# A change to a kernel

A Trainium2 kernel in Tile. Each change is traced through the code before it is run; then its result is given, and at the end why.

## The inputs

From the reference program:

~~~python
D_MODEL = 1024
BATCH = 1
SEQ = 256
DEPTH = 1
GRID_W = 64
CTX_LEN = 256
N_DIR = 2
CONV_K = 5
CHUNK = 64
EPS = 1e-6
FFN_RES = 0.5
D_FF = 2816
GDN_HEADS = 8
GDN_DK = 128
GDN_DV = 128
GDN_QK = GDN_HEADS * GDN_DK
GDN_V = GDN_HEADS * GDN_DV
MB_INNER = 2 * D_MODEL
MB_HEADDIM = 64
MB_HEADS = MB_INNER // MB_HEADDIM
MB_GROUPS = 2
MB_HPG = MB_HEADS // MB_GROUPS
MB_STATE = 128
MB_XBC = MB_INNER + 2 * MB_GROUPS * MB_STATE
IN_SIZES = (2 * GDN_QK + GDN_V, GDN_V, N_DIR * GDN_HEADS, N_DIR * GDN_HEADS, MB_INNER, MB_XBC, N_DIR * MB_HEADS, 2 * D_MODEL)
D_IN = 2 * GDN_QK + 2 * GDN_V + 2 * N_DIR * GDN_HEADS + MB_INNER + MB_XBC + N_DIR * MB_HEADS + 2 * D_MODEL
kernel_name = "hybrid_gdn_ssd_macaron_prefix"
_first_inputs = setup_inputs
_narrow_inputs = setup_inputs
~~~

The reference program's inputs, by name, type and shape:

~~~text
x: float32 [1, 256, 1024]
c: float32 [1, 1024]
ctx: float32 [1, 256, 1024]
c_ctx: float32 [1024]
w_ada: float32 [1, 1024, 9216]
b_ada: float32 [1, 9216]
norm_g: float32 [1, 3, 1024]
ffn_w_gu: float32 [1, 2, 1024, 5632]
ffn_w_down: float32 [1, 2, 2816, 1024]
w_in: float32 [1, 1024, 10848]
gdn_conv_w: float32 [1, 5, 3072]
gdn_A_log: float32 [1, 2, 8]
gdn_dt_bias: float32 [1, 2, 8]
gdn_norm_g: float32 [1, 128]
mb_conv_w: float32 [1, 5, 2560]
mb_conv_b: float32 [1, 2560]
mb_A_log: float32 [1, 2, 32]
mb_dt_bias: float32 [1, 2, 32]
mb_D: float32 [1, 32]
mb_norm_g: float32 [1, 2048]
w_branch_gdn: float32 [1, 1024, 1024]
w_branch_mb: float32 [1, 2048, 1024]
w_out: float32 [1, 1024, 1024]
final_g: float32 [1024]
~~~

## The kernel

This version passes the check below. Parts that the changes do not touch are left out, as marked.

~~~python
from contextlib import ExitStack
import concourse.bass as bass
import concourse.tile as tile
from concourse import mybir
F32 = mybir.dt.float32
F32R = mybir.dt.float32r
AF = mybir.ActivationFunctionType
ALU = mybir.AluOpType
AX = mybir.AxisListType
PSUM = bass.MemoryType.PSUM
DRAM = bass.MemoryType.DRAM
P = 128
D = 1024
KD = 8
NL = 256
NT = 512
FF = 2816
MF = 22
EPS = 1e-6
TF = (2, 3, 0, 1)
TB = (3, 2, 1, 0)
S4 = 16
BANKS = dict(mm=2, tr=1, ch=2, sd=1, mg=2)
NRAW, NHI, NLO = 3, 3, 3
TAGS = dict(tA=4, tS=3, tL=2, tM=2, tZ=2)
T4 = 2
NCV = 2
POOLC = lambda t, s: s == 1
ZLO = ("pool",)
PLAN = """9/block_decay 10/k9 5/elim 13/dts 19/g5 20/v2 g10 v7 13/chain_start m0 s0 m1 s1 m2 m3 22/q9 B_part x17 lat_h C_part
    30/zB5 zA9 g17 chain_out 13/s2 s3 15/ssd_pre h40 50/y0 51/gdn_out 52/y1 70/mb_out"""
NG = 5
GQ = 0
SSE = "gvg"
EST = ("t4", "tt")
XDT = "c4"
YOT = "tS"
XWT = "tA"
SSX = "vvvv"
SSY = "vv"
ZK = ()
ZV = 9
L2T = ('ch', 'tr')
GRT = ('c4', 'tt')
BG = (3, 0, 3)
WLO = ("dve", "dve")
TC_KW = dict(schedule_with_timeline_sim=True)
CHUNKS = ((8, 8, 4, 2), (6, 6, 6, 4))
PASSES = (((0, 8), (8, 8), (16, 4), (20, 2)), ((0, 6), (6, 6), (12, 6), (18, 4)))
SQE = "gvgv"
NF = 3
KLO = ("pool", "pool")
KSP = 4
NQ = 0
KCV = ("tt", 4)
PGT = ("sd",)
L2B = ("tr",)
KL = ("pool",)
GL = ("dve",)
MDE = "gv"
ADA_PE = [(0, 0), (1, 0), (2, 0)]
ADA_G = [(1, 1), (3, 0), (4, 1), (5, 0), (6, 1), (7, 0)]
def body(tc, I, out, dbg=None):
    nc = tc.nc
    with ExitStack() as ctx:
        Kernel(tc, ctx, I, out, dbg).run()
class Ks:
    def __init__(self, kern, nk, n, name, dt=F32R, lazy=False, tag="s4"):
        w = min(nk, 1024 // n)
        self.new = lambda: (kern.s4 if tag == "s4" else kern.tt)([P, w, n], name, dt)
        self.t = [None if lazy else self.new() for _ in range(-(-nk // w))]
        self.w = w
    def __getitem__(self, k):
        if self.t[k // self.w] is None:
            self.t[k // self.w] = self.new()
        return self.t[k // self.w][:, k % self.w]
class Packed:
    def __init__(self, t):
        self.t = t
    def __getitem__(self, k):
        j = k // 2
        return self.t[j // 2 * 2][:, k % 2, NL * (j % 2):NL * (j % 2) + NL]
class Ring:
    def __init__(self, kern, nslots, name, tag="s4"):
        if tag == "s4":
            t = [kern.s4([P, 2, 512], f"{name}{i}") for i in range(nslots)]
        else:
            t = [kern.tp.tile([P, 2, 512], F32, tag=tag, bufs=nslots, name=f"{name}{i}") for i in range(nslots)]
        self.b = [x[:, j] for x in t for j in range(2)]
        self.i = 0
    def __call__(self, shape=None):
        a = self.b[self.i % len(self.b)]
        self.i += 1
        if shape is None:
            return a
        if len(shape) == 2:
            return a[:, 0:shape[1]]
        return a[:, 0:shape[1] * shape[2]].rearrange("p (a b) -> p a b", a=shape[1])
class Kernel:
    def __init__(self, tc, ctx, I, out, dbg):
        self.tc, self.nc, self.I, self.out = tc, tc.nc, I, out
        self.dbg = dbg or (lambda name, ap: None)
        pool = lambda name, bufs=1, **kw: ctx.enter_context(tc.tile_pool(name=name, bufs=bufs, **kw))
# ... lines 104 to 113 left out
    def const(self, shape, name, dt=F32):
        return self.cp.tile(shape, dt, name=name)
    def load_const(self, name, shape, bcast=False):
        t = self.const(shape, name)
        src = self.I[name]
        self.nc.scalar.dma_start(t, src.to_broadcast(shape) if bcast else src)
        return t
    def s4(self, shape, name, dt=F32):
        return self.sp.tile(shape, dt, tag="s4", bufs=S4, name=name)
    def prio(self, p):
        self.tc.cur_priority = 1000000 * p
    def t4(self, shape, name, dt=F32, bufs=3):
        return self.tp.tile(shape, dt, tag="t4", bufs=T4, name=name)
    def t2(self, shape, name, dt=F32, tag="tA"):
        return self.tp.tile(shape, dt, tag=tag, bufs=TAGS[tag], name=name)
    def mmp(self, shape=(P, 512), name="acc"):
        return self.pm.tile(list(shape), F32, tag="mm", bufs=BANKS["mm"], name=name)
    def mm4(self, i, shape=(P, 512), name="acc"):
        return self.mmp(shape, name) if i % 4 < 2 else self.smp(shape, name, "mg")
    def smp(self, shape=(P, 512), name="psx", tag="tr"):
        return self.ps.tile(list(shape), F32, tag=tag, bufs=BANKS[tag], name=name)
    def unit(self, src, eng="dve", ahead=True, slots=None):
        nc = self.nc
        n = src.shape[-1]
        keep, self.tc.cur_priority = self.tc.cur_priority, self.wprio if ahead else self.tc.cur_priority
        raw = self.raw([P, n], "raw")
        (nc.gpsimd if eng == "pool" and GQ else nc.sync).dma_start(raw, src)
        if slots:
            hi, lo = slots([P, n], "whk", F32R), slots([P, n], "wlk", F32R)
        else:
            hi = self.wp.tile([P, n], F32R, tag="whi", bufs=NHI, name="whi")
            lo = self.wp.tile([P, n], F32R, tag="wlo", bufs=NLO, name="wlo")
        nc.scalar.copy(hi, raw)
        eng = nc.gpsimd if eng == "pool" else nc.vector
        eng.tensor_tensor(lo, raw, hi.bitcast(F32), op=ALU.subtract)
        if ahead:
# ... lines 150 to 152 left out
    def raw(self, shape, name):
        return self.wp.tile(shape, F32, tag="raw", bufs=NRAW, name=name)
    def mm3(self, acc, wh, wl, xh, xl, start, stop):
        mm = self.nc.tensor.matmul
        mm(acc, wh, xh, start=start, stop=False)
        mm(acc, wh, xl, start=False, stop=False)
        mm(acc, wl, xh, start=False, stop=stop)
    def run(self):
        self.prio(1)
        self.setup()
        h = self.norm_h(0, NT, self.ada_first())
        self.ffn(0, h, NT, self.ada_rest())
        self.mixer(self.norm_h(1, NT))
        self.ffn(1, self.norm_h(2, NL), NL, None)
        self.final()
    def setup(self):
        nc, I = self.nc, self.I
# ... lines 170 to 193 left out
        def tri(name, op, sign):
            t = self.const([P, P], name)
            nc.gpsimd.affine_select(out=t, in_=ones, pattern=[[-sign, P]], base=0, channel_multiplier=sign,
                                    compare_op=op, fill=0.0)
            return t
        self.ident = tri("ident", ALU.is_equal, 1)
# ... lines 200 to 202 left out
    def ada_col(self, w, s, out, pool=False):
        if pool:
            pr = self.t4([P, D], "adap")
            self.nc.gpsimd.tensor_tensor(pr, w, self.cs[s], op=ALU.mult)
            self.nc.scalar.activation(pr, pr, AF.Copy, accum_out=out)
            return
        self.nc.vector.tensor_tensor_reduce(
            out=self.junk, in0=w, in1=self.cs[s], scale=1.0, scalar=0.0,
            op0=ALU.mult, op1=ALU.add, accum_out=out)
    def ada_first(self):
        nc, V = self.nc, self.nc.vector
# ... lines 214 to 217 left out
        def load():
            k = len(loads)
            if k < KD:
                loads.append(Ks(self, 2, D, "wada", F32))
                for c in range(2):
                    nc.sync.dma_start(loads[k][c], self.I["wada01"][k, c])
# ... lines 224 to 249 left out
        def gen():
            for t in range(16, 72):
                w = self.raw([P, D], "wadat")
                nc.sync.dma_start(w, self.I["wadaT"][t - 16])
                for s in range(2 if t < 40 else 1):
                    self.ada_col(w, s, self.ada[s][:, t:t + 1], POOLC(t, s))
                if t in (23, 39, 47, 71):
                    lo = {23: 16, 39: 24, 47: 40, 71: 48}[t]
                    for s in range(2 if t < 40 else 1):
                        a = self.ada[s][:, lo:t + 1]
                        nc.vector.tensor_tensor(a, a, self.b_ada[:, lo:t + 1], op=ALU.add)
                yield
        return gen()
    def rsqrt(self, out, in_, scale, eps):
        self.nc.vector.tensor_scalar(out=out, in0=in_, scalar1=scale, scalar2=eps, op0=ALU.mult, op1=ALU.add)
        mh = self.mhalf
        if len(out.shape) == 3:
            mh = mh.rearrange("p (a o) -> p a o", o=1)
        self.nc.gpsimd.tensor_tensor(out, out, mh.to_broadcast(list(out.shape)), op=ALU.pow)
# ... lines 269 to 304 left out
        pr = self.smp([P, nt * P], "psr", tag)
# ... lines 306 to 308 left out
    def mod_cols(self, i, n):
        ns = n // NL
        sc = self.const([P, KD, ns], f"sc{i}")
        sh = self.const([P, KD, ns], f"sh{i}")
        for s in range(ns):
            a = self.ada[s]
            self.nc.vector.scalar_tensor_tensor(out=sc[:, :, s], in0=a[:, 24 * i + 8:24 * i + 16], scalar=1.0,
                                                in1=self.norm_g[:, i], op0=ALU.add, op1=ALU.mult)
            self.nc.vector.tensor_copy(sh[:, :, s], a[:, 24 * i:24 * i + 8])
        for k in range(KD):
            yield sc[:, k], sh[:, k]
# ... lines 320 to 343 left out
    def all_h(self, gen):
        for hH, hL, k, cols in gen:
            pass
        return hH, hL
    def ffn(self, i, hg_, n, bg):
        nc, I = self.nc, self.I
# ... lines 350 to 366 left out
        for ch in CHUNKS[i]:
# ... lines 368 to 397 left out
            for k0, nk in ((k0, nk) for k0, nk in PASSES[i] if m0 <= k0 < m0 + ch):
                units = {}
                for grp in ([(1,), (0,)] if nk == 2 else [tuple(range(len(streams)))]):
                    g0, g1 = NL * grp[0], NL * grp[-1] + NL
                    for t in range(8 * nk):
# ... lines 403 to 409 left out
                        if k == 0:
                            acc = self.mm4(self.na, [P, g1 - g0])
                            self.na += 1
                        sl = slice((t % 8) * P, (t % 8) * P + P)
                        a = k0 - m0 + k
                        self.mm3(acc, wh[:, sl], wl[:, sl], aH[a][:, g0:g1], aL[a][:, g0:g1], k == 0, k == nk - 1)
# ... lines 416 to 424 left out
    def final(self):
        nc = self.nc
        fg = self.load_const("final_g", [P, KD])
        r = self.rstd_rows((0,), "rstdf")
        for k in range(KD):
            nc.scalar.activation(self.x[0][k], self.x[0][k], AF.Copy, scale=fg[:, k:k + 1])
        for j in range(4):
            y = self.t2([P, 2, NL], "y")
            nc.vector.tensor_tensor(y, self.x[0].t[j // 2][:, 2 * (j % 2):2 * (j % 2) + 2],
                                    r.rearrange("p (o n) -> p o n", o=1).to_broadcast([P, 2, NL]), op=ALU.mult)
            (nc.sync, nc.scalar)[j % 2].dma_start(self.out[:, 2 * j:2 * j + 2], y)
    def proj(self, name, u, hH, hL, n, lo="pool"):
        wh, wl = self.unit(self.I[name][u], lo)
        acc = self.mmp([P, n])
        for k in range(KD):
            sl = slice(k * P, k * P + P)
            self.mm3(acc, wh[:, sl], wl[:, sl], hH[k][:, 0:n], hL[k][:, 0:n], k == 0, k == KD - 1)
        return acc
    def conv_silu(self, acc, n, cw, outt=None, bias=None, cv=None):
        nc = self.nc
        R = n // 64
# ... lines 446 to 464 left out
    def mixer(self, hg):
        nc, I = self.nc, self.I
        wu = [self.abd_unit()] + [self.unit(I["wk"][h], KLO[h], slots=(self.c4, self.t4)[h]) for h in range(2)]
        accs = [self.mmp([96, NT]), self.mmp(), self.smp(name="acc", tag="mg")]
        late = []
        for hH, hL, k, cols in hg:
            for i, ((wh, wl), a) in enumerate(zip(wu, accs)):
                w = a.shape[0]
                sl = slice(k * w, k * w + w)
                arg = (a[:, cols], wh[:, sl], wl[:, sl], hH[k][:, cols], hL[k][:, cols], k == 0, k == KD - 1)
                if cols.start == 0 and k >= KSP:
# ... lines 476 to 481 left out
        self.xsd = self.dp.tile([P, KD, NL], F32, name="xsd")
# ... lines 483 to 490 left out
        G = dict(k=k, g=g, zB=zB, zA=zA, v=self.values(), x=self.xs_gen(), q=self.q_gen(), h=self.ssd_all())
        T = {}
# ... lines 493 to 507 left out
            else:
                getattr(self, a)()
        for q in G.values():
            assert next(q, 0) == 0
        self.prio(80)
    def mix_setup(self):
        nc, V = self.nc, self.nc.vector
        self.ncb = self.ne = 0
        self.cbuf = [self.const([P, 8, 68], f"cbuf{i}") for i in range(2)]
        for b in self.cbuf:
            nc.gpsimd.memset(b, 0.0)
        self.cwg = self.load_const("cwg", [P, 24, 5])
        self.cwm = self.load_const("cwm", [P, 20, 5])
        self.cbias = self.load_const("cbm", [P, 20])
        for t in (self.cwg, self.cwm, self.cbias):
            V.tensor_scalar(out=t, in0=t, scalar1=0.5, scalar2=None, op0=ALU.mult)
        self.mbd = self.load_const("mbD", [P, 32], True)
        self.mbg = self.load_const("mbg", [P, 16])
        self.sgn = self.load_const("sgn", [P, 1])
        self.gng = self.load_const("gng", [P, 1])
        V.tensor_scalar(out=self.gng, in0=self.gng, scalar1=0.5, scalar2=None, op0=ALU.mult)
        dt = lambda shape, name: self.dp.tile(shape, F32, name=name)
        self.gsd = dt([64, P], "gsd")
        self.asd = dt([P, P], "asd")
        self.ksc = dt([4, P, 8, P], "ksc")
        self.kTsc = dt([4, P, 8, P], "kTsc")
        self.vsc = dt([4, P, 8, P], "vsc")
        self.xsc = dt([4, P, 2048], "xsc")
        self.gsc = dt([16, P, NL], "gsc")
        self.zAsc = dt([8, P, NL], "zAsc")
        self.zsc = dt([2, 4, P, 512], "zsc")
        self.Gsd = dt([8, 4, P, P], "Gsd")
        self.Tsd = dt([P, 2, 32, 32], "Tsd")
    def abd_unit(self):
        nc = self.nc
        keep, self.tc.cur_priority = self.tc.cur_priority, self.wprio
        raw = self.raw([P, KD * 96], "rawabd")
        nc.sync.dma_start(raw, self.I["wabd"])
        wh = self.wp.tile([P, KD * 96], F32R, tag="whi", bufs=NHI, name="whabd")
        nc.scalar.copy(wh, raw)
        wl = self.wp.tile([P, KD * 96], F32R, tag="wlo", bufs=NLO, name="wlabd")
        nc.gpsimd.tensor_tensor(wl, raw, wh.bitcast(F32), op=ALU.subtract)
        self.wprio = self.tc.cur_priority
        self.tc.cur_priority = keep
        return wh, wl
    def softplus(self, sp, e, z2, x):
        nc, V = self.nc, self.nc.vector
        V.tensor_scalar(out=e, in0=x, scalar1=-1.0, scalar2=None, op0=ALU.mult)
        V.tensor_tensor(e, e, x, op=ALU.min)
        nc.scalar.activation(e, e, AF.Exp)
        V.tensor_scalar(out=sp, in0=e, scalar1=2.0, scalar2=None, op0=ALU.add)
        V.reciprocal(sp, sp)
        V.tensor_tensor(e, e, sp, op=ALU.mult)
        V.tensor_tensor(z2, e, e, op=ALU.mult)
        V.tensor_scalar(out=sp, in0=z2, scalar1=1.0 / 17, scalar2=None, op0=ALU.mult)
        for q in (15, 13, 11, 9, 7, 5, 3):
            V.scalar_tensor_tensor(out=sp, in0=sp, scalar=1.0 / q, in1=z2, op0=ALU.add, op1=ALU.mult)
        V.scalar_tensor_tensor(out=sp, in0=sp, scalar=1.0, in1=e, op0=ALU.add, op1=ALU.mult)
        V.tensor_scalar(out=x, in0=x, scalar1=0.0, scalar2=None, op0=ALU.max)
        V.scalar_tensor_tensor(out=sp, in0=sp, scalar=2.0, in1=x, op0=ALU.mult, op1=ALU.add)
    def abdt(self, acc):
        nc, V, I = self.nc, self.nc.vector, self.I
        C = self.const
        mm = nc.tensor.matmul
        ct = self.t2([96, NT], "abdc", tag="tM")
        nc.scalar.copy(ct, acc)
        pab = self.smp([P, 4, 96], "pab", "sd")
        for t in range(4):
            nc.tensor.transpose(pab[:, t], ct[:, t * P:t * P + P], self.ident[0:96, 0:96])
        ab = self.t2([P, 96], "abias", tag="tS")
        nc.scalar.dma_start(ab, I["abias"].to_broadcast([P, 96]))
        alog = self.alog = C([P, 80], "alogs")
        al = self.t2([P, 80], "alog", tag="tS")
        nc.scalar.dma_start(al, I["alog"].to_broadcast([P, 80]))
        ab3 = ab.rearrange("p (o c) -> p o c", o=1)
        xab = self.t2([P, 4, 32], "xab", tag="tS")
        V.tensor_tensor(xab, pab[:, :, 0:32], ab3[:, :, 0:32].to_broadcast([P, 4, 32]), op=ALU.add)
        xdt = self.xdt = C([P, 4, 64], "dt")
        V.tensor_tensor(xdt, pab[:, :, 32:96], ab3[:, :, 32:96].to_broadcast([P, 4, 64]), op=ALU.add)
        nc.scalar.activation(alog, al, AF.Exp)
        V.tensor_scalar(out=alog, in0=alog, scalar1=-1.0, scalar2=None, op0=ALU.mult)
        gb = self.t2([P, 4, 64], "gb", tag="tL")
        gc = gb[:, 0].rearrange("p (t u) -> p t u", t=4)
        nbt = self.nbt = C([P, 4, 16], "nbt")
        bt = self.bt = C([P, 4, 16], "bt")
        nc.scalar.activation(bt, xab[:, :, 16:32], AF.Exp, scale=-1.0)
        sp = self.t2([P, 4, 16], "spa", tag="tM")
        self.softplus(sp, C([P, 4, 16], "spe"), C([P, 4, 16], "spz"), xab[:, :, 0:16])
        g = C([P, 4, 16], "g16")
        V.tensor_tensor(g, sp, alog[:, 0:16].rearrange("p (o c) -> p o c", o=1).to_broadcast([P, 4, 16]), op=ALU.mult)
        V.tensor_scalar(out=bt, in0=bt, scalar1=1.0, scalar2=None, op0=ALU.add)
        V.reciprocal(bt, bt)
        V.tensor_scalar(out=nbt, in0=bt, scalar1=-1.0, scalar2=None, op0=ALU.mult)
        for i in (2, 3):
            V.tensor_copy(gb[:, i].rearrange("p (t u) -> p t u", t=4), nbt)
        pc = self.smp([P, 2, 4, 16], "pcs", "mg")
        for d, tri in enumerate((self.UT, self.LT)):
            mm(pc[:, 0, :, 8 * d:8 * d + 8], tri, g[:, :, 8 * d:8 * d + 8], start=True, stop=True)
        mm(pc[:, 1], self.ones, g, start=True, stop=True)
        V.tensor_copy(gc, pc[:, 0])
        V.tensor_copy(gb[:, 1], gb[:, 0])
        pr = self.smp([P, 2, P], "prow", "mg")
        for i in range(2):
            nc.tensor.transpose(pr[:, i], gb[:, 2 * i:2 * i + 2].rearrange("p a b -> p (a b)"), self.ident)
        rows = self.t2([64, P], "rows", tag="tL")
        nc.scalar.copy(rows, pr[0:64, 0])
        nc.scalar.dma_start(self.gsd, rows)
        self.gn, self.nb = C([P, 64], "gn"), C([P, 64], "nb")
        for hb in range(2):
            hs = slice(hb * 64, hb * 64 + 64)
            V.tensor_scalar(out=self.gn[hs], in0=pr[hs, 0, hs], scalar1=self.sgn[hs], scalar2=None, op0=ALU.mult)
            V.tensor_copy(self.nb[hs], pr[hs, 1, hs])
        self.gcA = C([P, 4, 16], "gcA")
        V.tensor_copy(self.gcA, gc)
        gc = self.gcA
        ngc = self.ngc = C([P, 4, 16], "ngc")
        V.tensor_scalar(out=ngc, in0=gc, scalar1=-1.0, scalar2=None, op0=ALU.mult)
        neg = self.neg = C([P, 4, 16], "neg")
        nc.scalar.activation(neg, gc, AF.Exp)
        V.tensor_scalar(out=neg, in0=neg, scalar1=-1.0, scalar2=None, op0=ALU.mult)
        wk = self.wk = C([P, 4, 16], "wk")
        V.tensor_tensor(wk, pc[:, 1], gc, op=ALU.subtract)
        nc.scalar.activation(wk, wk, AF.Exp)
        V.tensor_tensor(wk[:, :, 8:16], wk[:, :, 8:16], bt[:, :, 8:16], op=ALU.mult)
        egt = self.egt = C([P, 4, 16], "egt")
        nc.scalar.activation(egt, pc[:, 1], AF.Exp)
    def dts(self):
        nc, V = self.nc, self.nc.vector
        C = self.const
        mm = nc.tensor.matmul
        x = self.t2([P, 4, 64], "dtx", tag="tZ")
        e = self.t2([P, 4, 64], "dte", tag="tZ")
        z2 = self.t2([P, 4, 64], "dtz", tag="tL")
        V.tensor_copy(x, self.xdt)
        dt = self.dt = self.xdt
        self.softplus(dt, e, z2, x)
        g = self.t2([P, 4, 64], "dtg", tag="tL")
        V.tensor_tensor(g, dt, self.alog[:, 16:80].rearrange("p (o c) -> p o c", o=1).to_broadcast([P, 4, 64]), op=ALU.mult)
        pc = self.smp([P, 2, 4, 64], "pcd", "mg")
        for d, tri in enumerate((self.UT, self.LT)):
            mm(pc[:, 0, :, 32 * d:32 * d + 32], tri, g[:, :, 32 * d:32 * d + 32], start=True, stop=True)
        mm(pc[:, 1], self.ones, g, start=True, stop=True)
        gc = self.gc = C([P, 4, 64], "gc")
        V.tensor_copy(gc, pc[:, 0])
        gt = self.gt = C([P, 4, 64], "gt")
        V.tensor_copy(gt, pc[:, 1])
        pr = self.smp([P, P], "prow", "mg")
        nc.tensor.transpose(pr, gc[:, 0:2].rearrange("p t c -> p (t c)"), self.ident)
        rw = self.t2([P, P], "rows_a", tag="tL")
        nc.scalar.copy(rw, pr)
        nc.scalar.dma_start(self.asd, rw)
    def l2(self, src, n, dst, scale, eps, tags=("tr", "tr"), buf=None):
        nc, V = self.nc, self.nc.vector
        nt = n // P
        pv = self.smp([P, nt, P], "l2t", tags[0])
        for t in range(nt):
            nc.tensor.transpose(pv[:, t], src[:, t * P:t * P + P], self.ident)
        sq = buf([P, nt, P]) if buf else self.t2([P, nt, P], "l2q")
        nc.scalar.activation(sq, pv, AF.Square)
        r = self.tp.tile([P, nt], F32, tag="l2r", bufs=2, name="l2r")
        V.tensor_reduce(out=r, in_=sq, op=ALU.add, axis=AX.X)
        self.rsqrt(r, r, scale, eps)
        tok = self.t2([P, nt, P], "l2n")
        V.tensor_tensor(tok, pv, r.rearrange("p (t o) -> p t o", o=1).to_broadcast([P, nt, P]), op=ALU.mult)
        pb = self.smp([P, n], "l2b", tags[1])
        for t in range(nt):
            nc.tensor.transpose(pb[:, t * P:t * P + P], tok[:, t], self.ident)
        nc.scalar.copy(dst, pb)
        return tok
    def keys(self, accs):
        nc = self.nc
        N = self.N = self.n8([P, 2, 32, 32], "N")
        cv = Ring(self, KCV[1], "kcv", KCV[0])
        kb = Ring(self, 3, "kb", "ring")
        for h in range(8):
            acc = accs[h] if h < len(accs) else self.proj("wk", h, self.hH, self.hL, NT, KL[h % len(KL)])
            s = self.conv_silu(acc, NT, self.cwg[:, 8 + h], cv=cv)
            kT = self.t2([P, NT], "kT", tag="tS")
            tok = self.l2(s, NT, kT, 1.0, EPS, ("ch", L2B[h % len(L2B)]), kb)
            nc.scalar.dma_start(self.kTsc[:, :, h].rearrange("t p c -> p t c"), kT.rearrange("p (t c) -> p t c", t=4))
            nc.scalar.dma_start(self.ksc[:, :, h].rearrange("t p c -> p t c"), tok)
            pg = self.smp([P, 4, P], "pg", PGT[h % len(PGT)])
            for t in range(4):
                ts = slice(t * P, t * P + P)
                nc.tensor.matmul(pg[:, t], kT[:, ts], kT[:, ts], start=True, stop=True)
            G = kb([P, 4, P])
            nc.scalar.copy(G, pg)
            nc.sync.dma_start(self.Gsd[h].rearrange("t r c -> r t c"), G)
            for hb in range(2):
                for sb in range(2):
                    hs = slice(hb * 64 + sb * 32, hb * 64 + sb * 32 + 32)
                    for d in range(2):
                        r = hb * 64 + 8 * d + h
                        (nc.sync, nc.scalar)[NQ * d].dma_start(N[r:hb * 64 + 64:16, sb], self.Gsd[h, :, hs, hs])
            yield
    def block_decay(self):
        nc, G = self.nc, self.nc.gpsimd
        gn, nb = self.gn, self.nb
        self.D = []
        for sb in range(2):
            D = self.c4([P, 32, 32], "D")
            row, col = self.bc(gn[:, 32 * sb:32 * sb + 32], 32, 32), self.rep(gn[:, 32 * sb:32 * sb + 32], 32)
            G.tensor_tensor(D, row, col, op=ALU.subtract)
            G.affine_select(out=D, in_=D, pattern=[[1, 32], [-1, 32]], base=0, channel_multiplier=0,
                            compare_op=ALU.is_gt, fill=-1e30)
            nc.scalar.activation(D, D, AF.Exp)
            G.tensor_tensor(D, D, self.bc(nb[:, 32 * sb:32 * sb + 32], 32, 32), op=ALU.mult)
            self.D.append(D)
    def decay(self, t, d):
        nc = self.nc
        gr = self.c4([P, 8, P], "gr")
        src = self.gsd[16 * t + 8 * d:16 * t + 8 * d + 8].rearrange("(o h) p -> o h p", o=1)
        nc.sync.dma_start(gr, src.to_broadcast([P, 8, P]))
        E = self.c4([P, 8, P], "E")
        s = -1 if d == 0 else 1
        nc.gpsimd.affine_select(out=E, in_=gr, pattern=[[0, 8], [-s, P]], base=0, channel_multiplier=s,
                                compare_op=ALU.is_ge, fill=-1e30)
        for h in range(8):
# ... lines 726 to 728 left out
    def tt(self, shape, name, dt=F32):
        return self.tp.tile(shape, dt, tag="tt", bufs=4, name=name)
    def kt(self, shape, name):
        return self.tp.tile(shape, F32, tag="kt", bufs=2, name=name)
    def c4(self, shape, name, dt=F32):
        return self.tp.tile(shape, dt, tag="c4", bufs=2, name=name)
    @staticmethod
    def bc(ap, n, w):
        return ap.rearrange("p (h o) -> p h o", o=1).to_broadcast([ap.shape[0], n, w])
    @staticmethod
    def rep(ap, n):
        return ap.rearrange("p (o c) -> p o c", o=1).to_broadcast([ap.shape[0], n, ap.shape[1]])
    def n8(self, shape, name):
        return self.sp.tile(shape, F32, tag="n8", bufs=1, name=name)
    def elim(self):
        nc, V, N = self.nc, self.nc.vector, self.N
        for sb in range(2):
            V.tensor_tensor(N[:, sb], N[:, sb], self.D[sb], op=ALU.mult)
        for k in range(1, 31):
            nr = 31 - k
# ... lines 749 to 752 left out
            V.tensor_tensor(o, o, tmp, op=ALU.add)
        for sb in range(2):
            V.memset(N[:, sb].rearrange("p r c -> p (r c)")[:, 0:1024:33], 1.0)
        nc.sync.dma_start(self.Tsd, N)
    def tok_major(self, s, dst, name):
        nc = self.nc
        pv = self.smp([P, 4, P], "ptm")
        for t in range(4):
            nc.tensor.transpose(pv[:, t], s[:, t * P:t * P + P], self.ident)
        xt = self.t2([P, 4, P], name)
        nc.scalar.copy(xt, pv)
        nc.scalar.dma_start(dst, xt)
    def values(self):
        for h in range(8):
            acc = self.proj("wv", h, self.hH, self.hL, NT)
            s = self.conv_silu(acc, NT, self.cwg[:, 16 + h])
            self.tok_major(s, self.vsc[:, :, h].rearrange("t p c -> p t c"), "vt")
            yield
    def lat_h(self):
        nc = self.nc
        for i, X in enumerate((self.hH, self.hL)):
            for j in (0, 2):
                dst, src = X.t[j][:, :, NL:NT], X.t[j + 1].bitcast(F32)[:, :, 0:NL]
                if i:
                    nc.vector.tensor_copy(dst, src)
                else:
                    nc.scalar.copy(dst, src)
        self.hH, self.hL = Packed(self.hH.t), Packed(self.hL.t)
    def q_gen(self):
        qT = self.qT = Ks(self, 8, NL, "qT", F32)
        for h in range(8):
            acc = self.proj("wq", h, self.hH, self.hL, NL)
            s = self.conv_silu(acc, NL, self.cwg[:, h])
            self.l2(s, NL, qT[h], 128.0, 128.0 * EPS)
            yield
    def xs_gen(self):
        for m in range(16):
            acc = self.proj("wxs", m, self.hH, self.hL, NT)
            s = self.conv_silu(acc, NT, self.cwm[:, m], None, self.cbias[:, m:m + 1])
            self.tok_major(s, self.xsc[:, :, m * P:m * P + P].rearrange("t p c -> p t c"), "xst")
            yield
    def B_part(self):
        nc = self.nc
        BT = self.BT = self.s4([P, 2, NT], "BT")
        BC = self.s4([P, 1024], "BC")
        self.CT = BC[:, 0:512].rearrange("p (g n) -> p g n", g=2)
        Btok = self.Btok = BC[:, 512:1024].rearrange("p (t g n) -> p t g n", t=2, g=2)
        for gi in range(2):
# ... lines 801 to 803 left out
            for t in range(2):
                nc.tensor.transpose(pv[:, t], BT[:, gi, NL + t * P:NL + t * P + P], self.ident)
            nc.scalar.copy(Btok[:, :, gi], pv)
    def C_part(self):
        for gi in range(2):
            acc = self.proj("wBC", 2 + gi, self.hH, self.hL, NL)
            self.conv_silu(acc, NL, self.cwm[:, 18 + gi], self.CT[:, gi], self.cbias[:, 18 + gi:19 + gi])
    def zB_gen(self):
        nc, V = self.nc, self.nc.vector
        for cb in range(4):
            accs = [self.mmp([P, 512]) for _ in range(2)]
            for kk in range(4):
                wh, wl = self.unit(self.I["wzB"][4 * cb + kk], ZLO[kk % len(ZLO)])
                for j in range(2):
                    k = 2 * kk + j
                    wsl = slice(512 * j, 512 * j + 512)
                    for t in range(2):
                        sl = slice(t * P, t * P + P)
                        mm = nc.tensor.matmul
                        mm(accs[t], self.hH[k][:, sl], wh[:, wsl], start=k == 0, stop=False)
                        mm(accs[t], self.hH[k][:, sl], wl[:, wsl], start=False, stop=False)
                        mm(accs[t], self.hL[k][:, sl], wh[:, wsl], start=False, stop=k == 7)
            for t in range(2):
                th = self.t2([P, 512], "zbt", tag="tZ")
# ... lines 828 to 831 left out
    def zA_gen(self):
        nc, V = self.nc, self.nc.vector
        for m in range(8):
            acc = self.proj("wzA", m, self.hH, self.hL, NL, ZLO[m % len(ZLO)])
            th = self.t2([P, NL], "zth", tag="tZ")
            nc.scalar.activation(th, acc, AF.Tanh, scale=0.5)
            V.scalar_tensor_tensor(out=th, in0=th, scalar=1.0, in1=acc, op0=ALU.add, op1=ALU.mult)
            nc.scalar.dma_start(self.zAsc[m], th)
            yield
    def g_gen(self):
        for m in range(16):
            acc = self.proj("wg", m, self.hH, self.hL, NL, GL[m % len(GL)])
            th = self.t2([P, NL], "gth", tag="tZ")
            self.nc.scalar.activation(th, acc, AF.Tanh, scale=0.5)
            self.nc.scalar.dma_start(self.gsc[m], th)
            yield
    def merge(self, s):
        nc, V = self.nc, self.nc.vector
        tiles = (TF[s], TB[s])
        bt, nbt, bc = self.bt, self.nbt, self.bc
        lo, hi = slice(0, 64), slice(64, 128)
        idl, idh = self.ident[lo, lo], self.ident[hi, hi]
        TT = [self.tt([P, 8, P], f"TT{d}") for d in range(2)]
        TD = self.t2([P, 8, 64], "TD", tag="tM")
        V.memset(TT[0][hi, :, lo], 0.0)
        V.memset(TT[1][lo, :, hi], 0.0)
        for r in (0, 64):
            V.memset(TT[1][r:r + 32, :, r + 32:r + 64], 0.0)
            V.memset(TD[r:r + 32, :, 32:64], 0.0)
        Lm = self.tp.tile([P, 16, 96], F32, tag="lm", bufs=1, name="Lm")
        L21, L10 = Lm[:, :, 0:64], Lm[:, :, 64:96]
        RA, RB = self.t4([P, 16, 64], "RA"), self.t2([P, 16, 32], "RB", tag="tL")
        q4 = [slice(32 * i, 32 * i + 32) for i in range(4)]
        c2 = [slice(0, 32), slice(32, 64)]
        part = lambda d, q: TD[q4[q], :, c2[q % 2]] if d == 0 else TT[1][q4[q], :, q4[q]]
        for d in range(2):
            t = tiles[d]
            nc.sync.dma_start(L21[hi, 8 * d:8 * d + 8], self.Gsd[:, t, 64:128, 0:64].rearrange("h r c -> r h c"))
            g = self.gsd[16 * t + 8 * d:16 * t + 8 * d + 8].rearrange("(o h) p -> o h p", o=1)
            nc.sync.dma_start(RA[hi, 8 * d:8 * d + 8], g[:, :, 0:64].to_broadcast([64, 8, 64]))
            src = self.Tsd.rearrange("(b j h) s r c -> b j s r h c", b=2, h=8)
            for q in range(4):
                nc.sync.dma_start(part(d, q), src[q // 2, 2 * t + d, q % 2])
            for hb in range(2):
                r0 = 64 * hb
                nc.sync.dma_start(L10[q4[2 * hb + 1], 8 * d:8 * d + 8],
                                  self.Gsd[:, t, r0 + 32:r0 + 64, r0:r0 + 32].rearrange("h r c -> r h c"))
                nc.sync.dma_start(RB[r0:r0 + 64, 8 * d:8 * d + 8], g[:, :, r0:r0 + 32].to_broadcast([64, 8, 32]))
        MS, MM = (V if c == "v" else nc.gpsimd for c in MDE)
        for d in range(2):
            ds = slice(8 * d, 8 * d + 8)
            for rows, A in ((hi, RA), (slice(0, P), RB)):
                a, b = A[rows, ds], bc(self.gcA[rows, tiles[d], ds], 8, A.shape[2])
                MS.tensor_tensor(a, *((b, a) if d == 0 else (a, b)), op=ALU.subtract)
        for rows, A, L in ((q4[1], RB, L10), (q4[3], RB, L10), (hi, RA, L21)):
            nc.scalar.activation(A[rows], A[rows], AF.Exp)
            MM.tensor_tensor(L[rows], L[rows], A[rows], op=ALU.mult)
        px = self.smp([P, 2, 8, 32], "pTx", "mg")
        pw = self.smp([P, 2, 8, 32], "pTw", "mg")
        B1 = self.t2([P, 2, 8, 32], "TB1", tag="tM")
        mm = nc.tensor.matmul
        for q in (1, 3):
            for d in range(2):
                for h in range(8):
                    mm(px[q4[q], d, h], part(d, q)[:, h], self.ident[q4[q], q4[q]], start=True, stop=True)
        for q in (1, 3):
            for d in range(2):
                V.tensor_tensor(B1[q4[q], d], px[q4[q], d], bc(nbt[q4[q], tiles[d], 8 * d:8 * d + 8], 8, 32), op=ALU.mult)
        for q in (0, 2):
            for d in range(2):
                for h in range(8):
                    mm(pw[q4[q], d, h], L10[q4[q + 1], 8 * d + h], B1[q4[q + 1], d, h], start=True, stop=True)
        for q in (0, 2):
            nc.scalar.copy(B1[q4[q]], pw[q4[q]])
        for q in (0, 2):
            for d in range(2):
                for h in range(8):
                    mm(px[q4[q + 1], d, h], B1[q4[q], d, h], part(d, q)[:, h], start=True, stop=True)
        for q in (0, 2):
            nc.scalar.copy(TD[q4[q + 1], :, c2[0]], px[q4[q + 1], 0])
            V.tensor_copy(TT[1][q4[q + 1], :, q4[q]], px[q4[q + 1], 1])
        t0, t1 = tiles
        pf, pb = (self.smp([P, 8, 64], f"pTa{d}", "mg") for d in range(2))
        for h in range(8):
            mm(pf[lo, h], TD[lo, h], idl, start=True, stop=True)
            mm(pf[hi, h], TD[hi, h], idh, start=True, stop=True)
        for h in range(8):
            mm(pb[hi, h], TT[1][hi, h, hi], idh, start=True, stop=True)
        Z = Lm[:, :, 0:64].rearrange("p (d h) c -> p d h c", d=2)
        Wt = B1.rearrange("p d h c -> p (d h c)").rearrange("p (h c) -> p h c", c=64)[hi]
        V.tensor_tensor(TT[0][hi, :, hi], pf[hi], bc(bt[hi, t0, 0:8], 8, 64), op=ALU.mult)
        V.tensor_tensor(Wt, pb[hi], bc(bt[hi, t1, 8:16], 8, 64), op=ALU.mult)
        V.tensor_tensor(TT[0][lo, :, lo], pf[lo], bc(bt[lo, t0, 0:8], 8, 64), op=ALU.mult)
        pf, pb = (self.smp([P, 8, 64], f"pTz{d}", "mg") for d in range(2))
        for h in range(8):
            mm(pf[lo, h], L21[hi, h], TT[0][hi, h, hi], start=True, stop=True)
        for h in range(8):
            mm(pb[lo, h], L21[hi, 8 + h], Wt[:, h], start=True, stop=True)
        nc.scalar.copy(Z[lo, 0], pf[lo])
        nc.scalar.copy(Z[lo, 1], pb[lo])
        pf, pb = (self.smp([P, 8, 64], f"pTu{d}", "mg") for d in range(2))
        for h in range(8):
            mm(pf[lo, h], TD[lo, h], Z[lo, 0, h], start=True, stop=True)
        for h in range(8):
            mm(pb[hi, h], Z[lo, 1, h], TT[1][lo, h, lo], start=True, stop=True)
        V.tensor_tensor(TT[0][lo, :, hi], pf[lo], bc(nbt[lo, t0, 0:8], 8, 64), op=ALU.mult)
        nc.scalar.activation(TT[1][hi, :, lo], pb[hi], AF.Copy, scale=-1.0)
        return TT
    def chain_start(self):
        self.ch = Ring(self, 3, "ch", "ring")
        self.S = self.n8([P, 16, P], "S")
    def chain_out(self):
        self.o = [self.s4([P, 8, P], f"o{t}") for t in range(2)]
        for t in range(2):
            self.nc.gpsimd.memset(self.o[t], 0.0)
    def chain_step(self, s, TT):
        nc, V = self.nc, self.nc.vector
        ch, S, bc = self.ch, self.S, self.bc
        lat = s >= 2
        for d in range(2):
            t = (TF[s], TB[s])[d]
            ts = slice(t * P, t * P + P)
            if s > 0:
                kT = self.kt([P, 8, P], "kTt")
                nc.sync.dma_start(kT, self.kTsc[t])
            if lat:
                QK, Qi = self.decay(t, d)
                for q in range(2):
                    hq = slice(4 * q, 4 * q + 4)
                    pq = self.smp([P, 4, P], "pq", "ch")
                    for j in range(4):
# ... lines 963 to 966 left out
                for j in range(2):
                    hs = slice(4 * j, 4 * j + 4)
                    nc.gpsimd.tensor_tensor(Qi[:, hs], Qi[:, hs], self.qT.t[j][:, :, ts], op=ALU.mult)
            hqs = [slice(4 * q, 4 * q + 4) for q in range(2)]
            vt = [ch([P, 4, P]) for _ in range(2)]
            for q in range(2):
                nc.sync.dma_start(vt[q], self.vsc[t, :, hqs[q]])
            if s < 3:
                kt = [ch([P, 4, P]) for _ in range(2)]
                for q in range(2):
                    nc.sync.dma_start(kt[q], self.ksc[t, :, hqs[q]])
            if s > 0:
                pp = [self.smp([P, 4, P], "pP", "ch") for _ in range(2)]
# ... lines 980 to 987 left out
            for q in range(2):
                us = slice(8 * d + 4 * q, 8 * d + 4 * q + 4)
                pn = self.smp([P, 4, P], "pn", "ch")
                for j in range(4):
# ... lines 992 to 1025 left out
        nc, V = self.nc, self.nc.vector
# ... lines 1027 to 1049 left out
        mg = self.mg = Ks(self, 8, NL, "mg", F32)
# ... lines 1051 to 1055 left out
    def ssd_pre(self):
        nc, V = self.nc, self.nc.vector
        gt, gc, dt = self.gt, self.gc, self.dt
# ... lines 1059 to 1087 left out
        BT, CT = self.BT, self.CT
# ... lines 1089 to 1098 left out
    def ssd_off(self, gi, hf):
        nc, V, G = self.nc, self.nc.vector, self.nc.gpsimd
# ... lines 1101 to 1103 left out
        EW, ED, EO = (V if c == "v" else G for c in SSE)
# ... lines 1105 to 1139 left out
    def ssd_diag(self, gi, hf, i):
        nc, V, G = self.nc, self.nc.vector, self.nc.gpsimd
# ... lines 1142 to 1144 left out
        EW, ED, EO = (V if c == "v" else G for c in SSE)
        h0 = 32 * d + 16 * gi + 8 * hf
# ... lines 1147 to 1156 left out
        E = getattr(self, EST[self.ne % len(EST)])([P, 8, P], "Es")
# ... lines 1158 to 1164 left out
        py = self.smp([P, 8, 64], "pyd", ("sd", "tr")[t])
# ... lines 1166 to 1168 left out
    def ssd_gate(self, gi, hf):
        nc, V = self.nc, self.nc.vector
        y, xl = self.yx[gi, hf]
        for t in range(2):
            zt = self.t2([P, 512], "zt", tag="tL")
            nc.sync.dma_start(zt, self.zsc[t, 2 * gi + hf])
            V.tensor_tensor(y[:, t], y[:, t], zt, op=ALU.mult)
            nc.scalar.activation(zt, y[:, t], AF.Square, accum_out=self.rsum[:, t, gi, hf:hf + 1])
    def ssd_norm(self, gi):
        V = self.nc.vector
        r = self.const([P, 2], f"yr{gi}")
        V.tensor_tensor(r, self.rsum[:, :, gi, 0], self.rsum[:, :, gi, 1], op=ALU.add)
        self.rsqrt(r, r, 1.0 / 1024, 4 * EPS)
        for hf in range(2):
            y = self.yx[gi, hf][0]
            for t in range(2):
                V.tensor_scalar(out=y[:, t], in0=y[:, t], scalar1=r[:, t:t + 1], scalar2=None, op0=ALU.mult)
    def ssd_all(self):
# ... lines 1187 to 1191 left out
        yield
        for n, q in enumerate(qs):
            for i in range(4):
                self.ssd_diag(*q, i)
# ... lines 1196 to 1203 left out
    def ssd_out(self, gi):
        nc, V = self.nc, self.nc.vector
# ... lines 1206 to 1208 left out
        for c2 in range(4):
            pv = self.smp([P, 2, NL], "pyb", "tr")
            for j in range(2):
                c = 2 * c2 + j
                for t in range(2):
                    nc.tensor.transpose(pv[:, j, t * P:t * P + P], y[c // 4][:, t, (c % 4) * P:(c % 4) * P + P], self.ident)
            for j in range(2):
                c = 2 * c2 + j
# ... lines 1217 to 1220 left out
    def mb_out(self):
        nc, V, I = self.nc, self.nc.vector, self.I
        mg = self.mg
        mH = Ks(self, 8, NL, "mH")
        mL = Ks(self, 8, NL, "mL")
        for m in range(8):
            acc = self.mmp([P, NL])
            for u in range(2):
                wh, wl = self.unit(I["wbm"][2 * m + u])
                yH, yL = self.yb[u]
                for k in range(8):
                    sl = slice(k * P, k * P + P)
                    self.mm3(acc, wh[:, sl], wl[:, sl], yH[k], yL[k], u == 0 and k == 0, u == 1 and k == 7)
            gb = self.t2([P, NL], "gb", tag="tL")
            nc.sync.dma_start(gb, self.gsc[8 + m])
            V.scalar_tensor_tensor(out=gb, in0=gb, scalar=1.0, in1=acc, op0=ALU.add, op1=ALU.mult)
            V.tensor_tensor(gb, gb, mg[m], op=ALU.add)
            nc.scalar.copy(mH[m], gb)
            V.tensor_tensor(mL[m], gb, mH[m].bitcast(F32), op=ALU.subtract)
        self.x[0] = Ks(self, KD, NL, "xl", F32)
        gm = self.const([P, 8], "gmix")
        V.tensor_scalar(out=gm, in0=self.ada[0][:, 40:48], scalar1=0.5, scalar2=None, op0=ALU.mult)
        for m in range(8):
            acc = self.proj("wo", m, mH, mL, NL, "dve")
            xs = self.x[0][m]
            xo = self.t2([P, NL], "xo", tag="tL")
            nc.sync.dma_start(xo, self.xsd[:, m])
            V.scalar_tensor_tensor(out=xs, in0=acc, scalar=gm[:, m:m + 1], in1=xo, op0=ALU.mult, op1=ALU.add)
def _tiles(w, pairs):
    import numpy as np
    K, M = w.shape
    t = w.reshape(K // 128, 128, M // 128, 128)
    n = len(pairs) // 8
    o = np.empty((n, 128, 8, 128), w.dtype)
    for i, (m, k) in enumerate(pairs):
        o[i // 8, :, i % 8] = t[k, :, m]
    return o.reshape(n, 128, 1024)
def layout(inp):
    import numpy as np
    A = {}
    c = np.ascontiguousarray
    A["xl"] = c(inp["x"][0].T.reshape(8, 128, 256).transpose(1, 0, 2))
    A["xc"] = c(inp["ctx"][0].T.reshape(8, 128, 256).transpose(1, 0, 2))
    cc = np.stack([inp["c"][0], inp["c_ctx"]], 0)
    A["cT"] = c(cc.reshape(2, 8, 128).transpose(2, 1, 0))
    A["crow"] = c(cc[None])
    wa = inp["w_ada"][0]
    w1 = np.empty((8, 2, 128, 1024), wa.dtype)
    for k in range(8):
        for cc in range(2):
            blk = wa[:, 1024 * cc + 128 * k:1024 * cc + 128 * k + 128]
            w1[k, cc] = blk.reshape(8, 128, 128).transpose(1, 0, 2).reshape(128, 1024) if (k, cc) in ADA_PE else blk.T
    A["wada01"] = w1
    A["wadaT"] = c(wa[:, 2048:].T.reshape(56, 128, 1024))
    A["b_ada"] = c(inp["b_ada"][0].reshape(72, 128).T)
    A["norm_g"] = c(inp["norm_g"][0].reshape(3, 8, 128).transpose(2, 0, 1))
    A["final_g"] = c(inp["final_g"].reshape(8, 128).T)
    full = lambda M, K: [(m, k) for m in range(M // 128) for k in range(K // 128)]
    for i in range(2):
        gu = inp["ffn_w_gu"][0, i]
        A[f"wgu{i}"] = _tiles(gu, [(m + 22 * g, k) for m in range(22) for g in range(2) for k in range(8)])
        A[f"wdn{i}"] = _tiles(inp["ffn_w_down"][0, i], [(m, k0 + k) for k0, nk in PASSES[i] for m in range(8) for k in range(nk)])
    for i, nm in enumerate((3, NF)):
        gu = inp["ffn_w_gu"][0, i].reshape(8, 128, 44, 128)
        if nm:
            A[f"wgs{i}"] = c(np.stack([gu[:, :, m + 22 * g] for m in range(nm) for g in range(2)], 2).reshape(8, 128, 256 * nm))
    w = inp["w_in"][0]
    cut = np.cumsum([0, 1024, 1024, 1024, 1024, 16, 16, 2048, 2048, 256, 256, 64, 2048])
    q, k, v, za, a, b, zb, xs, B, C, dt, gt = [w[:, cut[i]:cut[i + 1]] for i in range(12)]
    A["wk"], A["wv"], A["wq"], A["wzA"] = (_tiles(t, full(1024, 1024)) for t in (k, v, q, za))
    A["wg"] = _tiles(gt, full(2048, 1024))
    A["wxs"] = _tiles(xs, full(2048, 1024))
    A["wBC"] = _tiles(np.concatenate([B, C], 1), full(512, 1024))
    A["wzB"] = c(zb.reshape(4, 2, 128, 4, 512).transpose(3, 0, 2, 1, 4).reshape(16, 128, 1024))
    A["wabd"] = c(np.concatenate([a, b, dt], 1).reshape(8, 128, 96).transpose(1, 0, 2).reshape(128, 768))
    z = np.zeros(16, np.float32)
    A["abias"] = c(np.concatenate([inp["gdn_dt_bias"].reshape(16), z, inp["mb_dt_bias"].reshape(64)])[None])
    A["alog"] = c(np.concatenate([inp["gdn_A_log"].reshape(16), inp["mb_A_log"].reshape(64)])[None])
    A["sgn"] = np.where(np.arange(128) // 8 % 2 == 0, 1, -1).astype(np.float32).reshape(128, 1)
    A["mbD"] = c(inp["mb_D"].reshape(1, 32))
    A["mbg"] = c(inp["mb_norm_g"].reshape(16, 128).T)
    A["gng"] = c(inp["gdn_norm_g"].reshape(128, 1))
    A["cwg"] = c(inp["gdn_conv_w"][0].reshape(5, 24, 128).transpose(2, 1, 0))
    A["cwm"] = c(inp["mb_conv_w"][0].reshape(5, 20, 128).transpose(2, 1, 0))
    A["cbm"] = c(inp["mb_conv_b"].reshape(20, 128).T)
    A["wbg"] = _tiles(inp["w_branch_gdn"][0], full(1024, 1024))
    A["wbm"] = _tiles(inp["w_branch_mb"][0], full(1024, 2048))
    A["wo"] = _tiles(inp["w_out"][0], full(1024, 1024))
    return A
def kernel(**inputs):
    import numpy as np
    import concourse.bacc as bacc
    from concourse.bass_utils import run_bass_kernel_spmd as run
    nc = bacc.Bacc("TRN2", target_bir_lowering=False, num_devices=1)
    arrays = layout(inputs)
    I = {n: nc.dram_tensor("in_" + n, a.shape, mybir.dt.from_np(a.dtype), kind="ExternalInput").ap()
         for n, a in arrays.items()}
    out = nc.dram_tensor("out_0", (128, 8, 256), F32, kind="ExternalOutput").ap()
# ... lines 1319 to 1321 left out
    y = r.results[0]["out_0"]
    return np.ascontiguousarray(y.transpose(2, 1, 0).reshape(1, 256, 1024))
~~~

## The check

Each version is built for the chip and then run in the instruction-level simulator with its race detector on. The run must end, and the outputs must be finite and agree with the reference within bounds. A version can fail by a data race, a semaphore race, a deadlock, NaN or inf, wrong values, a read of memory that it has not written, or a refusal by the build. The simulator fills memory that was never written with NaN and refuses most reads of bytes that still belong to an earlier tile. Tile gives a tile its slot at its first write; tiles of one tag take their slots in the order in which the code first writes them, while other ready work may be reordered; a deadlock over slots is found when the kernel is built.

## Change 1, to the kernel above

~~~diff
--- before.py
+++ after.py
@@ -51,7 +51,7 @@
 NF = 3
 KLO = ("pool", "pool")
 KSP = 4
-NQ = 0
+NB = (3, 5, 7)
 KCV = ("tt", 4)
 PGT = ("sd",)
 L2B = ("tr",)
@@ -523,7 +523,6 @@
             V.tensor_scalar(out=t, in0=t, scalar1=0.5, scalar2=None, op0=ALU.mult)
         self.mbd = self.load_const("mbD", [P, 32], True)
         self.mbg = self.load_const("mbg", [P, 16])
-        self.sgn = self.load_const("sgn", [P, 1])
         self.gng = self.load_const("gng", [P, 1])
         V.tensor_scalar(out=self.gng, in0=self.gng, scalar1=0.5, scalar2=None, op0=ALU.mult)
         dt = lambda shape, name: self.dp.tile(shape, F32, name=name)
@@ -536,7 +535,7 @@
         self.gsc = dt([16, P, NL], "gsc")
         self.zAsc = dt([8, P, NL], "zAsc")
         self.zsc = dt([2, 4, P, 512], "zsc")
-        self.Gsd = dt([8, 4, P, P], "Gsd")
+        self.Gsd = dt([8, 4, P + 1, P], "Gsd")
         self.Tsd = dt([P, 2, 32, 32], "Tsd")
     def abd_unit(self):
         nc = self.nc
@@ -586,8 +585,12 @@
         V.tensor_tensor(xdt, pab[:, :, 32:96], ab3[:, :, 32:96].to_broadcast([P, 4, 64]), op=ALU.add)
         nc.scalar.activation(alog, al, AF.Exp)
         V.tensor_scalar(out=alog, in0=alog, scalar1=-1.0, scalar2=None, op0=ALU.mult)
-        gb = self.t2([P, 4, 64], "gb", tag="tL")
-        gc = gb[:, 0].rearrange("p (t u) -> p t u", t=4)
+        gb = self.t2([P, 64], "gb", tag="tM")
+        sel = [self.t2([P, 16, 4, 2], f"sel{i}", tag="tL") for i in range(2)]
+        for q in sel:
+            nc.gpsimd.memset(q, 0.0)
+        halves = slice(0, 64), slice(64, P)
+        gc = gb.rearrange("p (t u) -> p t u", t=4)
         nbt = self.nbt = C([P, 4, 16], "nbt")
         bt = self.bt = C([P, 4, 16], "bt")
         nc.scalar.activation(bt, xab[:, :, 16:32], AF.Exp, scale=-1.0)
@@ -598,25 +601,27 @@
         V.tensor_scalar(out=bt, in0=bt, scalar1=1.0, scalar2=None, op0=ALU.add)
         V.reciprocal(bt, bt)
         V.tensor_scalar(out=nbt, in0=bt, scalar1=-1.0, scalar2=None, op0=ALU.mult)
-        for i in (2, 3):
-            V.tensor_copy(gb[:, i].rearrange("p (t u) -> p t u", t=4), nbt)
+        for hb, hs in enumerate(halves):
+            V.tensor_copy(sel[1][hs, :, :, hb], nbt[hs].rearrange("p t u -> p u t"))
         pc = self.smp([P, 2, 4, 16], "pcs", "mg")
         for d, tri in enumerate((self.UT, self.LT)):
             mm(pc[:, 0, :, 8 * d:8 * d + 8], tri, g[:, :, 8 * d:8 * d + 8], start=True, stop=True)
         mm(pc[:, 1], self.ones, g, start=True, stop=True)
         V.tensor_copy(gc, pc[:, 0])
-        V.tensor_copy(gb[:, 1], gb[:, 0])
-        pr = self.smp([P, 2, P], "prow", "mg")
-        for i in range(2):
-            nc.tensor.transpose(pr[:, i], gb[:, 2 * i:2 * i + 2].rearrange("p a b -> p (a b)"), self.ident)
-        rows = self.t2([64, P], "rows", tag="tL")
+        for hb, hs in enumerate(halves):
+            V.tensor_copy(sel[0][hs, :, :, hb], pc[hs, 0].rearrange("p t u -> p u t"))
+        pr = self.smp([P, 3, P], "prow", "mg")
+        nc.tensor.transpose(pr[0:64, 0], gb, self.ident)
+        for i, q in enumerate(sel):
+            q = q.rearrange("p u t b -> p (u t b)")
+            nc.tensor.transpose(pr[:, 1 + i], q, self.ident)
+        rows = self.t2([64, P], "rows", tag="tM")
         nc.scalar.copy(rows, pr[0:64, 0])
         nc.scalar.dma_start(self.gsd, rows)
         self.gn, self.nb = C([P, 64], "gn"), C([P, 64], "nb")
-        for hb in range(2):
-            hs = slice(hb * 64, hb * 64 + 64)
-            V.tensor_scalar(out=self.gn[hs], in0=pr[hs, 0, hs], scalar1=self.sgn[hs], scalar2=None, op0=ALU.mult)
-            V.tensor_copy(self.nb[hs], pr[hs, 1, hs])
+        for i, q in ((1, self.gn), (2, self.nb)):
+            V.tensor_reduce(out=q, in_=pr[:, i].rearrange("p (b c) -> p c b", b=2), op=ALU.add, axis=AX.X)
+        V.tensor_scalar(out=self.gn[64:P], in0=self.gn[64:P], scalar1=-1.0, scalar2=None, op0=ALU.mult)
         self.gcA = C([P, 4, 16], "gcA")
         V.tensor_copy(self.gcA, gc)
         gc = self.gcA
@@ -692,13 +697,13 @@
                 nc.tensor.matmul(pg[:, t], kT[:, ts], kT[:, ts], start=True, stop=True)
             G = kb([P, 4, P])
             nc.scalar.copy(G, pg)
-            nc.sync.dma_start(self.Gsd[h].rearrange("t r c -> r t c"), G)
-            for hb in range(2):
-                for sb in range(2):
-                    hs = slice(hb * 64 + sb * 32, hb * 64 + sb * 32 + 32)
-                    for d in range(2):
-                        r = hb * 64 + 8 * d + h
-                        (nc.sync, nc.scalar)[NQ * d].dma_start(N[r:hb * 64 + 64:16, sb], self.Gsd[h, :, hs, hs])
+            nc.sync.dma_start(self.Gsd[h, :, 0:P].rearrange("t r c -> r t c"), G)
+            if h in NB:
+                h0 = max([0] + [q + 1 for q in NB if q < h])
+                src = self.Gsd[h0:h + 1].rearrange("h t r c -> (h t r c)").rearrange("(p s x) -> p s x", s=2, x=32 * (P + 1))
+                src = src[:, :, 0:32 * P].rearrange("p s (r c) -> p s r c", c=P)[:, :, :, 0:32]
+                for d in range(2):
+                    nc.sync.dma_start(N[64 * d + 8 * h0:64 * d + 8 * h + 8], src)
             yield
     def block_decay(self):
         nc, G = self.nc, self.nc.gpsimd
@@ -869,9 +874,9 @@
             nc.sync.dma_start(L21[hi, 8 * d:8 * d + 8], self.Gsd[:, t, 64:128, 0:64].rearrange("h r c -> r h c"))
             g = self.gsd[16 * t + 8 * d:16 * t + 8 * d + 8].rearrange("(o h) p -> o h p", o=1)
             nc.sync.dma_start(RA[hi, 8 * d:8 * d + 8], g[:, :, 0:64].to_broadcast([64, 8, 64]))
-            src = self.Tsd.rearrange("(b j h) s r c -> b j s r h c", b=2, h=8)
+            src = self.Tsd.rearrange("(d h t b) s r c -> d t b s r h c", d=2, t=4, b=2)
             for q in range(4):
-                nc.sync.dma_start(part(d, q), src[q // 2, 2 * t + d, q % 2])
+                nc.sync.dma_start(part(d, q), src[d, t, q // 2, q % 2])
             for hb in range(2):
                 r0 = 64 * hb
                 nc.sync.dma_start(L10[q4[2 * hb + 1], 8 * d:8 * d + 8],
@@ -1296,7 +1301,6 @@
     z = np.zeros(16, np.float32)
     A["abias"] = c(np.concatenate([inp["gdn_dt_bias"].reshape(16), z, inp["mb_dt_bias"].reshape(64)])[None])
     A["alog"] = c(np.concatenate([inp["gdn_A_log"].reshape(16), inp["mb_A_log"].reshape(64)])[None])
-    A["sgn"] = np.where(np.arange(128) // 8 % 2 == 0, 1, -1).astype(np.float32).reshape(128, 1)
     A["mbD"] = c(inp["mb_D"].reshape(1, 32))
     A["mbg"] = c(inp["mb_norm_g"].reshape(16, 128).T)
     A["gng"] = c(inp["gdn_norm_g"].reshape(128, 1))
~~~

### Trace

1. The hunks in order.
   - The constant `NQ` becomes `NB = (3, 5, 7)`.
   - The load of `self.sgn` goes, and so does its host array.
   - `Gsd` grows from 128 to 129 rows per (h, t).
   - `gb` shrinks to [P, 64] and moves from tag tL to tM. Two `sel` tiles [P, 16, 4, 2] take tL, and `rows` moves to tM.
   - `pr` becomes [P, 3, P] in tag mg. `gn` and `nb` now come from `tensor_reduce`.
   - In `keys`, the per-head DMAs into `N` become two DMAs per batch of heads.
   - The `Tsd` view in `merge` is re-indexed.

2. Removed names. The printed users of `NQ` and `self.sgn` are exactly the removed lines, and `A["sgn"]` leaves together with `load_const("sgn"...)`. Lines left out of `decay`, `elim` and others cannot be inspected for them.

3. Partition order of the solve. The old order was r = 64·hb + 16·t + 8·d + h. The `sel` flattening `(u t b)` with u = 8d + h gives 8u + 2t + b = 64d + 8h + 2t + b. The destination `N[64 * d + 8 * h0:64 * d + 8 * h + 8]` uses 64d + 8h plus eight (t, b) pairs. The view `"(d h t b) s r c"` with d=2, t=4, b=2 infers h=8 and has the same weights 64, 8, 2, 1. All three agree.

4. Is every element of `sel` written before the transposes? `nc.gpsimd.memset(q, 0.0)` covers each tile whole. The copies then fill column b = 0 on partitions 0–63 and b = 1 on 64–127. Output `sel[1][hs, :, :, hb]` is [64, 16, 4], and `nbt[hs].rearrange("p t u -> p u t")` is [64, 16, 4]. `pc[hs, 0]` is [64, 4, 16] and rearranges to the same shape. Pool touches only SBUF here, and the PSUM read is by VectorE. Each copy's two operands start at the same partition, 0 or 64.

5. The transposes. `gb` [128, 64] goes to `pr[0:64, 0]` [64, 128]; each `sel` flattens to [128, 128] and goes to `pr[:, 1 + i]`. `pr` takes 3·128·4 = 1536 bytes, inside a 2 KiB bank. Do the three writes disturb each other through the written bits? The Trainium skill's PSUM page says a first matmul clears bits over the bank but not data, and nothing accumulates across these three disjoint column ranges. `pr[64:128, 0]` stays unwritten, and the sole reader of column block 0 is `rows`, from `pr[0:64, 0]`.

6. The reduction. `pr[:, i].rearrange("p (b c) -> p c b", b=2)` is [128, 64, 2]; summing over b adds token c of half 0 to token 64 + c. For a partition with b = 0 the second term is a zero from the memset, and for b = 1 the first is. So `gn[p, c]` is the cumulative value of token 64b + c, exactly, in fp32. For example p = 75 is d=1, h=1, t=1, b=1: it takes `sel` column 75, u = 9, which is right. The sign: the old mask was −1 where (r // 8) is odd, that is d = 1; the new multiply on `self.gn[64:P]` hits exactly d = 1. It comes after the reduction in program order and Tile adds the wait on `gn`. `nb` receives no sign, as before.

7. `gsd`. Rows come from `gb` column 16t + u, so the row index is still 16t + 8d + h, which `decay` and `merge` read as `self.gsd[16 * t + 8 * d:...]`. Nothing shifts.

8. Slots. tM inside `abdt`: `ct`, `spa`, `gb`, `rows`, over two slots. `ct` dies at the `pab` transposes, before `gb` needs its slot; `spa` dies at `g`, before `rows` needs its. `gb` lives on to `V.tensor_copy(self.gcA, gc)`, overlapping only `rows`. In tL the two `sel` tiles occupy both slots and die at their transposes; no other tL tile is printed in `abdt`.
   Could this close a cycle with mg? mg holds the third mixer accumulator, `pc` and `pr` over two slots, so `pr` waits for either the accumulator's reader, `conv_silu`, or the readers of `pc`. If `conv_silu` used tM for a tile written after `rows`, and the slot of `pc` did not come free first, a cycle could arise. Its tags and the call order in `mixer` are in left-out lines, so no finding rests on it. The new sizes (512 B or less) are below the 2 KiB tiles already in these tags.

9. The skewed read. One (h, t) block is 129·128 = 16512 elements. `"(p s x)"` with s=2, x = 32·129 = 4128 makes a p span 8256, half a block, so p = (h, t, b). The wanted diagonal block starts at row and column 64b + 32s, offset (64b + 32s)·129 = 8256b + 4128s: an exact match. Within it, `0:32 * P` viewed with c = 128 and cut to 32 columns gives r·128 + c.
   Does any element fall in the pad row, which is never written? The largest is b=1, s=1, r=31, c=31: 12384 + 3968 + 31 = 16383, the last element of row 127. The intermediate slice reaches 16479, but the column cut drops that tail. No pad element is read.

10. The batches. h=3: h0 = 0, 4·4·2 = 32 partitions, `N[0:32]` and `N[64:96]`. h=5: h0 = max(0, 4) = 4, 16 partitions, `N[32:48]` and `N[96:112]`. h=7: h0 = 6, `N[48:64]` and `N[112:128]`. Together all 128 are written once before `elim`. Source and destination are both [n, 2, 32, 32]; the partition is dim 0 of the SBUF side, as the Trainium skill's SBUF page requires, and the innermost run is 32 contiguous floats.
    Is a four-dimension copy accepted? The source's p and s merge, while the destination's s, r, c merge; the common shape stays four dimensions. The Trainium skill does not say what a plain DMA's dimension limit is, so this remains a build risk without a printed line to decide it.

11. Order between the `Gsd` writes and the batched read. Both are accesses to one Tile DRAM tile, so Tile tracks the read-after-write for every head of the batch and waits on DMA completion, which the Trainium skill's DMA page says queue order alone would not give. The write `self.Gsd[h, :, 0:P].rearrange("t r c -> r t c")` is [128, 4, 128], matching `G`.

12. Consumers. `block_decay` and the printed lines of `elim` treat partitions uniformly, so the permutation is invisible there; four `elim` lines are left out. `merge` reads `Gsd[:, t, 64:128, 0:64]`, with rows below 128, and `src[d, t, q // 2, q % 2]` as [r, h, c] = [32, 8, 32], matching `part(d, q)`.

13. Weighing. No certain fault is found. The riskiest new access is the skewed `src` into `N`; `x=32 * (P + 1)` with the row-padded `Gsd` makes it land on the diagonal blocks and stop at element 16383. What is left is the four-dimension DMA at build, then a slot cycle through unseen lines. The forecast is a pass.

Verdict before the run: it passes the check (chance of passing: 77 in 100).

### Result

The version passed the check.

## Why change 1 passed

A near version failed with a data race:

~~~text
PsumBankConflict: PSUM bank conflict (core 0): PE WRITE(prow_3330) and the earlier PE WRITE(prow_3330) both use PSUM bank 2, partitions 0-31, and nothing orders them: the earlier instruction is PE instruction #1927 and engine PE is only synchronized with PE instructions through #1913. PSUM collision: two Tensor Engine matmuls from different row tiles (stationary operands at SBUF partitions 0 and 64, tiling mode 64x128) write the same PSUM bank quadrant (partitions 0-127 and 0-127) without ordering. The PE array runs different row tiles of one tiling mode concurrently; on trn2 this is NRT error 1004 (PSUM_COLLISION) at 4 or more fp32 columns per matmul and silently wrong sums at 1-2 columns.
[cut]
~~~

From that version to this one:

~~~diff
--- before.py
+++ after.py
@@ -615,13 +615,12 @@
         for i, q in enumerate(sel):
             q = q.rearrange("p u t b -> p (u t b)")
-            for hb, hs in enumerate(halves):
-                mm(pr[:, 1 + i, 0:64], q[hs], self.ident[hs, hs], start=hb == 0, stop=hb == 1)
+            nc.tensor.transpose(pr[:, 1 + i], q, self.ident)
         rows = self.t2([64, P], "rows", tag="tM")
         nc.scalar.copy(rows, pr[0:64, 0])
         nc.scalar.dma_start(self.gsd, rows)
         self.gn, self.nb = C([P, 64], "gn"), C([P, 64], "nb")
-        V.tensor_copy(self.gn[0:64], pr[0:64, 1, 0:64])
-        V.tensor_scalar(out=self.gn[64:P], in0=pr[64:P, 1, 0:64], scalar1=-1.0, scalar2=None, op0=ALU.mult)
-        V.tensor_copy(self.nb, pr[:, 2, 0:64])
+        for i, q in ((1, self.gn), (2, self.nb)):
+            V.tensor_reduce(out=q, in_=pr[:, i].rearrange("p (b c) -> p c b", b=2), op=ALU.add, axis=AX.X)
+        V.tensor_scalar(out=self.gn[64:P], in0=self.gn[64:P], scalar1=-1.0, scalar2=None, op0=ALU.mult)
         self.gcA = C([P, 4, 16], "gcA")
         V.tensor_copy(self.gcA, gc)
~~~

The likeliest break was the build of `gn` and `nb` in `abdt`: the two token halves of each `sel` must be added into the 64 columns of `gn` and `nb`.

The near version added them on TensorE, with `mm(pr[:, 1 + i, 0:64], q[hs], self.ident[hs, hs], start=hb == 0, stop=hb == 1)`. Its operands started at partitions 0 and 64, so they sat in two row tiles of mode 64x128. Both wrote one bank of `prow`, and the message names PE #1927 as the earlier write, while PE is synchronized with PE only through #1913. The message does not quote the source lines, but this loop is the only differing code with such operands.

The rule comes from the message and the PSUM page: row tiles of one tiling mode run concurrently, software must keep them apart in a bank and quadrant, and the chip reports error 1004 at 4 or more fp32 columns. Here each matmul writes 64.

The passing version uses `nc.tensor.transpose(pr[:, 1 + i], q, self.ident)`. Each transpose contracts all 128 partitions, so there is no second row tile, and the three fill separate column blocks of `pr`. The addition moves to VectorE's `tensor_reduce`, where the `memset` zeros make each sum one token's value.

The trace in hindsight. The recounted steps 3 to 7 and 9 hold. Steps 4 to 6 decided it: zeroed `sel`, full 128-partition transposes into disjoint columns, then a pairwise sum. Step 5 asked whether the three writes disturb each other but tested only the written bits; it did not test row tiles, the near version's danger, though its own shapes [128, 64] and [128, 128] close it. The pass settles, for the checker, the four-dimension copy left open in step 10 and the slot cycle left open in step 8. Steps 2, 8 and 12 could not inspect left-out lines of `decay`, `elim`, `conv_silu` and `mixer`. A chip run is not run.

To carry over. When a change sums partition halves on TensorE, check whether matmuls with operands starting at partitions 0 and 64 write the same PSUM bank and quadrant. Accumulating with start and stop flags does not order two row tiles.
